# A change to a kernel

A Trainium2 kernel in raw Bass. Each change is traced through the code before it is run; then its result is given, and at the end why.

## The inputs

From the reference program:

~~~python
D_MODEL = 1024
BATCH = 1
SEQ = 1024
DEPTH = 1
CTX_LEN = 256
GRID_W = 64
D_MIX = D_MODEL
HEAD_DIM = 64
D_ATTN = D_MIX // 2
N_Q_HEADS = D_ATTN // HEAD_DIM
N_KV_HEADS = 2
Q_PER_KV = N_Q_HEADS // N_KV_HEADS
D_KV = N_KV_HEADS * HEAD_DIM
D_LRU = D_MIX - D_ATTN
LRU_BLOCKS = 8
LRU_BLOCK = D_LRU // LRU_BLOCKS
CONV_W = 4
CONV_PAD_LEFT = 2
RG_C = 8.0
ROPE_THETA = 10000.0
ROPE_FREQS = HEAD_DIM // 4
Q_BLOCK = 128
D_IN = D_ATTN + 2 * D_KV + 2 * D_LRU
PEER_HEADS = 8
PEER_NKEYS = 128
PEER_N = PEER_NKEYS * PEER_NKEYS
PEER_DKEY = 256
PEER_TOPK = 16
PEER_CHUNK = 128
N_MOD = 6
EPS = 1e-6
kernel_name = "hybrid_rglru_gqa_peer_prefix_dit"
_drawn_inputs = setup_inputs
def setup_inputs(seed: int = 0) -> dict:
    key = jax.random.key(seed)
    ks = jax.random.split(key, 26)
    f32 = jnp.float32
    def nrm(k, shape, scale):
        return jax.random.normal(k, shape, f32) * scale
    def gain(k, n):
        return 1.0 + 0.02 * jax.random.normal(k, (DEPTH, n), f32)
    a0 = jax.random.uniform(ks[25], (DEPTH, 2, D_LRU), f32, 0.9, 0.999)
    rg_lambda = jnp.log(a0) - jnp.log1p(-a0)
    return {
        "x": nrm(ks[0], (BATCH, SEQ, D_MODEL), 1.0),
        "c": nrm(ks[1], (BATCH, D_MODEL), 1.0),
        "ctx": nrm(ks[2], (BATCH, CTX_LEN, D_MODEL), 1.0),
        "c_ctx": nrm(ks[3], (D_MODEL,), 1.0),
        "w_mod": nrm(ks[4], (DEPTH, D_MODEL, N_MOD * D_MODEL), 0.5 * D_MODEL ** -0.5),
        "b_mod": nrm(ks[5], (DEPTH, N_MOD * D_MODEL), 0.01),
        "g_pre_mix": gain(ks[6], D_MODEL),
        "g_post_mix": gain(ks[7], D_MODEL),
        "g_pre_ffn": gain(ks[8], D_MODEL),
        "g_post_ffn": gain(ks[9], D_MODEL),
        "w_in": nrm(ks[10], (DEPTH, D_MODEL, D_IN), D_MODEL ** -0.5),
        "q_norm_g": gain(ks[11], HEAD_DIM),
        "k_norm_g": gain(ks[12], HEAD_DIM),
        "conv_w": nrm(ks[13], (DEPTH, CONV_W, D_LRU), CONV_W ** -0.5),
        "conv_b": nrm(ks[14], (DEPTH, D_LRU), 0.01),
        "rg_wa": nrm(ks[15], (DEPTH, 2, LRU_BLOCKS, LRU_BLOCK, LRU_BLOCK), LRU_BLOCK ** -0.5),
        "rg_ba": nrm(ks[16], (DEPTH, 2, D_LRU), 0.01),
        "rg_wi": nrm(ks[17], (DEPTH, 2, LRU_BLOCKS, LRU_BLOCK, LRU_BLOCK), LRU_BLOCK ** -0.5),
        "rg_bi": nrm(ks[18], (DEPTH, 2, D_LRU), 0.01),
        "rg_lambda": rg_lambda,
        "w_out": nrm(ks[19], (DEPTH, D_MIX, D_MODEL), D_MIX ** -0.5),
        "peer_wq": nrm(ks[20], (DEPTH, D_MODEL, PEER_HEADS * PEER_DKEY), D_MODEL ** -0.5),
        "peer_subkeys": nrm(ks[21], (DEPTH, PEER_HEADS, 2, PEER_NKEYS, PEER_DKEY // 2), (PEER_DKEY // 2) ** -0.5),
        "peer_u": nrm(ks[22], (DEPTH, PEER_N, D_MODEL), D_MODEL ** -0.5),
        "peer_v": nrm(ks[23], (DEPTH, PEER_N, D_MODEL), D_MODEL ** -0.5),
    }
def setup_inputs(seed=0):
    import zlib
    import numpy as np
    out = dict(_drawn_inputs(seed))
    spreads = {}
    factors = {'g_post_ffn': 8.0, 'q_norm_g': 8.0, 'k_norm_g': 8.0, 'rg_ba': 8.0, 'rg_bi': 6.926}
    for name, (base, spread) in spreads.items():
        noise = np.random.default_rng([zlib.crc32(name.encode()), seed]).standard_normal(out[name].shape)
        drawn = base * np.exp(spread * noise) if base else spread * noise
        out[name] = __import__('jax').numpy.asarray(drawn.astype(out[name].dtype))
    for name, factor in factors.items():
        out[name] = (out[name] * factor).astype(out[name].dtype)
    return out
~~~

## The kernel

This version passes the check below. Parts that the changes do not touch are left out, as marked.

~~~python
from contextlib import ExitStack
import numpy as np
import concourse.bass as bass
from concourse import mybir
ALU = mybir.AluOpType
ACT = mybir.ActivationFunctionType
AX = mybir.AxisListType.X
F32 = mybir.dt.float32
U32 = mybir.dt.uint32
P = 128
D = 1024
KT = D // P
# ... lines 13 to 16 left out
HD = 64
NQ, NKV = 8, 2
D_ATTN = NQ * HD
D_KV = NKV * HD
D_LRU = 512
LF = D_LRU // P
# ... lines 23 to 50 left out
OUT_AT, ROWS_AT, HXT_AT, Q_AT = 35, 43, 46, 48
# ... lines 52 to 56 left out
class Chain:
    def __init__(self, eng, sem):
        self.eng, self.sem, self.k = eng, sem, 0
    def step(self, ins):
        self.k += 1
        return ins.then_inc(self.sem, 1)
    def sync(self):
        self.eng.wait_ge(self.sem, self.k)
    def link(self, ins):
        self.step(ins)
        self.sync()
    def link_alone(self, ins, passed):
        self.link(ins)
        self.eng.sem_inc(passed, 1)
def layer(nc, t):
    with ExitStack() as ctx:
        def sb(name, shape, dt=F32):
            return ctx.enter_context(nc.sbuf_tensor(name, shape, dt))
        def sem(name):
            return ctx.enter_context(nc.semaphore(name))
# ... lines 77 to 88 left out
        G1, A2, B2, G2 = (32 * i for i in range(4))
# ... lines 90 to 93 left out
        small = sb("small", [P, 64])
# ... lines 95 to 169 left out
        wo = view(KT * D, KT, D)
        ring = view(RING * D, RING, D)
        xm_new, xm_next, xm_cur, hx_new = (view(D) for _ in range(4))
        mix = pr[:, 0:D]
        sq = pT.rearrange("p t n -> p (t n)")[:, 0:D]
        hxT = view(KT * P, KT, P)
# ... lines 176 to 179 left out
        ff = hxT.rearrange("p t n -> p (t n)")
# ... lines 181 to 183 left out
        tv = pr[:, D:D + 4 * TOPK].rearrange("p (i a k) -> p i a k", i=2, a=2)
# ... lines 185 to 188 left out
        q_tok = pr[:, 0:D]
        q_T = pT[:, 0:8, :]
        oneh = mix.rearrange("p (h k a) -> p h k a", h=4, k=TOPK)
# ... lines 192 to 196 left out
        psum = ctx.enter_context(nc.psum_tensor("psum", [P, 8 * 512], F32))
        def bank(b, n=1):
            return psum[:, 512 * b:512 * (b + n)]
# ... lines 200 to 227 left out
        S = {n: sem(n) for n in (
# ... lines 229 to 231 left out
            "silu_ready", "tanh_c", "g1_ready", "a2_ready", "b2_ready", "g2_ready",
            "modT_ready", "row_out", "modc_ready", "kvl_loaded", "w_q_loaded", "w_z_loaded", "x_loaded", "x_sq",
            "x_var", "x_sd", "xn_ready", "xT_first", "xT_ready", "hT_vec", "hT_act", "qkv_ready", "lru_ready",
            "z_ready", "lz_out", "qk_sq", "qk_var", "qk_sd", "rot_ready", "qkT_ready", "q_staged",
# ... lines 236 to 242 stand in the diff
            "q_out", "qT_ready", "qT_out", "qT_first", "qT_moved", "s_first", "s_ready",  "gate_in", "gate_exp",
            "top_passed", "idx_ready", "xm_moved", "idxT_ready", "idxT_copied", "hot_made", "u_opened",
            "v_opened", "u_used", "v_used",
# ... lines 246 to 254 left out
        def _(sp):
            for i, name in enumerate(("c", "c_ctx")):
                sp.dma_start(ccol[:, i, :], t[name].rearrange("(p t) -> p t", p=P)).then_inc(S["c_loaded"], 16)
            sp.dma_start(bmod[0:1, :], t["b_mod"][:, 0:2 * D]).then_inc(S["bmod_loaded"], 16)
            wmv = t["w_mod"].rearrange("(p t) n -> p t n", p=P)
            for i in range(4):
                dst = (wm_lo, wm_hi)[i // 2][:, 2 * (i % 2):2 * (i % 2) + 2, :]
                sp.dma_start(dst, wmv[:, 2 * i:2 * i + 2, 0:2 * D]).then_inc(S["wm_loaded%d" % i], 16)
# ... lines 263 to 265 left out
            sp.dma_start(acc[0:1, :, :], t["b_mod"][:, 2 * D:6 * D].rearrange("o (i n) -> o i n", i=8))\
# ... lines 267 to 269 left out
            sp.dma_start(w_kvl, w_inv[:, :, D_ATTN:QKV + D_LRU]).then_inc(S["kvl_loaded"], 16)
            sp.dma_start(cosr, t["cos"]).then_inc(S["tab_loaded"], 16)
            sp.dma_start(sinr, t["sin"]).then_inc(S["tab_loaded"], 16)
            for i, name in enumerate(("q_norm_g", "k_norm_g")):
                sp.dma_start(gq[:, i, :], t[name].broadcast_to([P, HD])).then_inc(S["tab_loaded"], 16)
# ... lines 275 to 279 left out
            for h in range(NQ):
                o = (h // 2 + NQ // NKV * (h % 2)) * HD
                sp.dma_start(w_q[:, :, HD * h:HD * h + HD], w_inv[:, :, o:o + HD]).then_inc(S["w_q_loaded"], 16)
# ... lines 283 to 286 left out
            for g, name in ((G1, "g_post_mix"), (A2, "g_pre_ffn"), (G2, "g_post_ffn")):
# ... lines 288 to 310 left out
            def store_l(f):
                sp.wait_ge(S["lru_out"], f + 1)
                sp.dma_start(l_scr[f], hf(f)[:, CTX + GAP:LW]).then_inc(S["lru_stored%d" % (f % 2)], 16)
            wqv = t["wq"].rearrange("(t p) n -> p t n", p=P)
            sp.wait_ge(S["qkv_ready"], NTOK)
            sp.wait_ge(S["lru_ready"], LF * NTOK // 2)
# ... lines 317 to 331 stand in the diff
                sp.dma_start(qc, q_scr[bass.ds(n, 1)].rearrange("o p (j c) -> (o p) j c", j=4))\
                    .then_inc(S["q_loaded"], 16)
                sp.wait_ge(S["out_half"], 2 * n)
                sp.dma_start(lc, l_scr[:, :, bass.ds(n * P, P)].rearrange("f p c -> p f c"))\
                    .then_inc(S["l_loaded"], 16)
            def load_x(n):
                wait(sp, "xm_moved", n)
                sp.dma_start(xm_new, t["xin"][bass.ds(n + NC_, 1)].rearrange("o p d -> (o p) d"))\
                    .then_inc(S["xc_loaded"], 16)
            def store(c):
                sp.wait_ge(S["out_ready"], c + 1)
                sp.dma_start(t["out"][bass.ds(c, 1)].rearrange("o p d -> (o p) d"), ff)\
                    .then_inc(S["out_stored"], 16)
                sp.wait_ge(S["out_stored"], 16 * c + 16)
                sp.sem_inc(S["ff_free"], 1)
            sp.sem_inc(S["ff_free"], 1)
# ... lines 348 to 363 left out
        def _(pool):
            ch = Chain(pool, S["pool_chain"])
            ch.link(nc.gpsimd.memset(ident[:, :], 0.0))
            ch.link(nc.gpsimd.affine_select(out=ident[:, :], in_=ident[:, :], compare_op=ALU.not_equal, fill=1.0,
# ... lines 368 to 375 left out
            ch.link(nc.gpsimd.memset(one_a2[A2:A2 + 1, :], 1.0))
# ... lines 377 to 399 left out
            pool.sem_inc(S["mod_summed"], 1)
# ... lines 401 to 410 left out
            def u_gather(c, j):
                if j % HALF_SLOTS == 0:
                    pool.wait_ge(S["idx_ready"], 2 * c + j // HALF_SLOTS + 1)
                    pool.sem_inc(S["u_opened"], 1)
                freed(c, u_place(c, j))
                gather("u", idx_u, j, slot(c, u_place(c, j)))
            def v_gather(c, j):
                if j == 0:
                    pool.wait_ge(S["idxT_copied"], c + 1)
                    pool.sem_inc(S["v_opened"], 1)
# ... lines 421 to 463 left out
        def _(act):
# ... lines 465 to 468 left out
            def x_norm(m):
                act.wait_ge(S["x_loaded"], 16 * m + 16)
                ch.link(A(junk, xp[:, 0, :], ACT.Square, accum_out=small[:, 0:1]))
                A(junk, xp[:, 1, :], ACT.Square, accum_out=small[:, 1:2]).then_inc(S["x_sq"], 1)
                act.wait_ge(S["x_var"], m + 1)
                A(small[:, 2:4], small[:, 2:4], ACT.Sqrt).then_inc(S["x_sd"], 1)
# ... lines 475 to 481 left out
            def pair(m, latent, more):
                lo = 0 if latent else D_ATTN
                for tt in range(2):
# ... lines 485 to 487 left out
                    A(swp[:, lo:640], psum[:, 2048 + lo:2048 + 640], ACT.Square).then_inc(S["qk_sq"], 1)
                    act.wait_ge(S["qk_var"], n + 1)
                    A(small[:, 16 + lo // HD:26], small[:, 16 + lo // HD:26], ACT.Sqrt).then_inc(S["qk_sd"], 1)
                    if tt and latent and more:
                        x_mod(m + 1, True)
                    if tt and not more:
                        act.wait_ge(S["lruk_ready"], 1)
                        act.wait_ge(S["mod_summed"], 1)
                        gate_r(0)
                    if tt == 0 or latent:
                        for f in range(LF):
# ... lines 499 to 505 left out
                            A(dst, bank(6 + f % 2)[:, 0:256], ACT.Copy).then_inc(S["lz_out"], 1)
# ... lines 507 to 509 left out
                    if latent:
                        act.wait_ge(S["qkT_ready"], n + 1)
                        wait(act, "q_stored", 16 * (n - 2))
                        A(qst, bank(4), ACT.Copy).then_inc(S["q_staged"], 1)
# ... lines 514 to 530 left out
            def gate_r(k):
# ... lines 532 to 534 left out
                A(tr[d], psum[:, 0:LW], ACT.Tanh, scale=0.5, bias=lrub[:, d, 0, k // 2:k // 2 + 1])\
# ... lines 536 to 543 left out
            def gate_i(k):
                d = k % 2
                act.wait_ge(S["gates_i"], k + 1)
                A(ti[d], psum[:, 0:LW], ACT.Tanh, scale=0.5, bias=lrub[:, d, 1, k // 2:k // 2 + 1])\
# ... lines 548 to 557 left out
            def lru_clamp(f):
                for d in range(2):
                    act.wait_ge(S["lru_m"], 2 * f + d + 1)
                    ch.step(A(bv[d], bv[d], ACT.Relu, scale=-1.0))
# ... lines 562 to 565 left out
            def probs(n, h):
                a, b = 44 + h % 2, 46 + h % 2
                act.wait_ge(S["negmax_ready"], n * NQ + h + 1)
                wait(act, "pt_ready", n * ATT_T + 3 * h)
                A(pr, psum[:, score_at(n):score_at(n) + KEYS], ACT.Exp, scale=HD ** -0.5, bias=small[:, a:a + 1],
                  accum_out=small[:, b:b + 1]).then_inc(S["probs_ready"], 1)
            def attention(n, early, cols):
                probs(n, 0)
                for h in range(NQ):
                    for g in range(3):
# ... lines 576 to 578 left out
                        A(pT[:, 4 * g:4 * g + k, :], bank(3 + l % 2 if early else 3)[:, 0:k * P], ACT.Copy)\
                            .then_inc(S["pt_out"], 1)
                    if h + 1 < NQ:
                        probs(n, h + 1)
                    cols(HEAD_EVERY * h + FIRST_T + 3)
                    act.wait_ge(S["pv_ready"], n * NQ + h + 1)
                    o = 64 * (h % 2)
                    pv = bank(5)[0:64, 128 * (h % 2):128 * (h % 2) + 128] if early else bank(3)[0:64, 0:P]
                    A(att[o:o + 64, h // 2, :], pv, ACT.Copy).then_inc(S["att_ready"], 1)
            def post(n, cols):
                cols(OUT_AT + 6)
                if n == 0:
# ... lines 591 to 597 stand in the diff
                act.wait_ge(S["xm_ready"], n + 1)
                A(sq, xm_new, ACT.Square, accum_out=small[:, 48:49]).then_inc(S["xm_sq"], 1)
# ... lines 600 to 609 stand in the diff
                    A(q_tok[:, 512 * (i % 2):512 * (i % 2) + 512], bank(i), ACT.Copy).then_inc(S["q_out"], 1)
                def move_qT(u):
                    cols(QT_AT[u])
                    act.wait_ge(S["qT_ready"], 2 * n + u - 1)
                    if u:
                        act.wait_ge(S["s_ready"], 2 * n + 1)
                    A(q_T, bank(2 * u, 2).rearrange("p (t n) -> p t n", t=8), ACT.Copy).then_inc(S["qT_out"], 1)
                if n == 0:
                    for i in range(4):
                        move_q(i)
                        act.wait_ge(S["qT_first"], i + 1)
                        A(q_T[:, 4 * (i % 2):4 * (i % 2) + 4, :], bank(i).rearrange("p (t n) -> p t n", t=4),
                          ACT.Copy).then_inc(S["qT_moved"], 1)
                    return
                move_q(0)
                move_q(1)
                move_qT(0)
                move_q(2)
                move_q(3)
                move_qT(1)
            def move_weights(c):
                act.wait_ge(S["wT_ready"], c + 1)
                ch.link(A(wT, wT_ps, ACT.Copy))
            def columns(c, lo, hi):
                for j in range(lo, hi):
                    i, n = j // QUADS, QP * (j % QUADS) + j // QUADS
                    act.wait_ge(S["v_used"], c * SLOTS + j + 1 - SELS) if j >= SELS else None
                    A(sel[:, j % SELS, :], hot[:, QP - 1 - i:2 * QP - 1 - i], ACT.Copy, scale=wT[:, n:n + 1])\
# ... lines 638 to 641 left out
            def move_sum(c):
                act.wait_ge(S["v_used"], (c + 1) * SLOTS)
                act.wait_ge(S["ff_free"], c + 1)
                A(ff, ffn, ACT.Copy).then_inc(S["ffn_out"], 1)
            def square_sum(c, s_done):
                act.wait_ge(S["s_ready"], s_done)
                act.wait_ge(S["ffn_out"], c + 1)
                A(sq, ff, ACT.Square, accum_out=small[:, 52:53]).then_inc(S["ffn_sq"], 1)
            def root(c):
                act.wait_ge(S["ffn_var"], c + 1)
                A(small[:, 53:54], small[:, 53:54], ACT.Sqrt).then_inc(S["ffn_sd"], 1)
# ... lines 653 to 664 left out
            def none(b):
                pass
            def move_pT(h, g):
                l, k = 3 * h + g, 4 if g < 2 else 2
                act.wait_ge(S["pt_ready"], l + 1)
                A(pT[:, 4 * g:4 * g + k, :], bank(6 + l % 2)[:, 0:k * P], ACT.Copy).then_inc(S["pt_out"], 1)
            def move_pv(h):
                o = 64 * (h % 2)
                act.wait_ge(S["pv_ready"], h + 1)
                A(att[o:o + 64, h // 2, :], first_pv(h), ACT.Copy).then_inc(S["att_ready"], 1)
# ... lines 675 to 702 left out
            move_pv(NQ - 3)
            lru_roots()
            for h in (NQ - 2, NQ - 1):
                for g in range(3):
# ... lines 707 to 712 stand in the diff
            attention(1, True, none)
            post(1, none)
            act.wait_ge(S["hot_made"], 1)
# ... lines 716 to 719 left out
            for k in range(NX - 2):
# ... lines 721 to 727 left out
                post(k + 2, cols)
# ... lines 729 to 738 left out
        def _(dve):
# ... lines 740 to 743 left out
            ch.link(V.scalar_tensor_tensor(csil, csil, 1.0, ccol, ALU.add, ALU.mult))
            ch.link(V.tensor_scalar(csil, csil, 0.5, None, ALU.mult))
            ch.link(V.tensor_copy(sil32[:, :, 0:2], csil.rearrange("p i t -> p t i")))
            dve.sem_inc(S["silu_ready"], 1)
            def x_norm(m):
                dve.wait_ge(S["x_sq"], m + 1)
                ch.step(V.tensor_scalar(small[:, 2:4], small[:, 0:2], 1.0 / D, EPS, ALU.mult, ALU.add))
                ch.sync()
                dve.sem_inc(S["x_var"], 1)
                dve.wait_ge(S["x_sd"], m + 1)
                ch.link(V.reciprocal(small[:, 4:6], small[:, 2:4]))
                ch.step(V.tensor_scalar(xp[:, 0, :], xp[:, 0, :], small[:, 4:5], None, ALU.mult))
                V.tensor_scalar(xp[:, 1, :], xp[:, 1, :], small[:, 5:6], None, ALU.mult)\
                    .then_inc(S["xn_ready"], 1)
            def x_mod(m, latent):
                sc_, sh_ = (0, 1) if latent else (2, 3)
                dve.wait_ge(S["xT_first"], m + 1)
                for kt in range(KT):
                    ins = V.tensor_scalar(tokens(m)[:, kt, 0:P], psum[:, kt * P:(kt + 1) * P],
                                          modc[:, sc_, kt:kt + 1], modc[:, sh_, kt:kt + 1], ALU.mult, ALU.add)
                ins.then_inc(S["hT_vec"], 1)
            def pair(m, latent, more):
                h0 = 0 if latent else NQ
                lo = h0 * HD
                for tt in range(2):
                    n = 2 * m + tt
                    dve.wait_ge(S["qk_sq"], n + 1)
                    ch.step(V.tensor_copy(v[:, bass.ds(n, 1), :].rearrange("p o d -> p (o d)"),
                                          psum[:, 2048 + 640:2048 + 768]))
                    ch.link(V.tensor_reduce(small[:, 16 + h0:26],
# ... lines 774 to 776 left out
                    dve.sem_inc(S["qk_var"], 1)
# ... lines 778 to 808 left out
                    dve.sem_inc(S["rot_ready"], 1)
# ... lines 810 to 831 left out
            def z_gelu(m):
# ... lines 833 to 835 left out
                dve.sem_inc(S["z_done"], 1)
            def lru_in(k):
                f, d = k // 2, k % 2
                dve.wait_ge(S["lru_a"], k + 1)
                V.scalar_tensor_tensor(bv[d], bv[d], 1.0, tr[d], ALU.add, ALU.mult).then_inc(S["lru_m"], 1)
                dve.wait_ge(S["i_out"], k + 1)
                V.scalar_tensor_tensor(ti[d], ti[d], 1.0, cu(f), ALU.add, ALU.mult).then_inc(S["lru_i"], 1)
            def conv(f):
# ... lines 844 to 848 left out
                dve.sem_inc(S["conv_done"], 1)
# ... lines 850 to 860 left out
            dve.sem_inc(S["modc_ready"], 1)
# ... lines 862 to 893 left out
            dve.sem_inc(S["lruk_ready"], 1)
# ... lines 895 to 897 left out
            def lru_scan(s):
# ... lines 899 to 901 left out
                dve.wait_ge(S["lru_i"], s + 1)
# ... lines 903 to 918 left out
                dve.sem_inc(S["lru_free"], 1)
            def join(f):
                y, g = hf(f)[:, lx], Z[:, f, :]
                if f == LF - 1:
                    ch.link(V.tensor_tensor(lc[:, f, :], y[:, 0:P], hb[:, CTX + GAP:CTX + GAP + P], ALU.add))
                    ch.link(V.scalar_tensor_tensor(lc[:, f, :], lc[:, f, :], 0.5, g[:, 0:P], ALU.mult, ALU.mult))
                    dve.sem_inc(S["lc_first"], 1)
                ch.link(V.tensor_tensor(y, y, hb[:, lx], ALU.add))
                if f < LF - 1:
                    ch.link(V.scalar_tensor_tensor(lc[:, f, :], y[:, 0:P], 0.5, g[:, 0:P], ALU.mult, ALU.mult))
                    dve.sem_inc(S["lc_first"], 1)
                ch.link(V.scalar_tensor_tensor(y, y, 0.5, g, ALU.mult, ALU.mult))
                dve.sem_inc(S["lru_out"], 1)
            def negmax(n, h):
                a = 44 + h % 2
                dve.wait_ge(S["scores_ready"], n * NQ + h + 1)
# ... lines 935 to 937 left out
            def normalise(n, h):
                b = 46 + h % 2
                dve.wait_ge(S["probs_ready"], n * NQ + h + 1)
                ch.link(V.reciprocal(small[:, b:b + 1], small[:, b:b + 1]))
                V.tensor_scalar(pr, pr, small[:, b:b + 1], None, ALU.mult).then_inc(S["probs_normed"], 1)
# ... lines 943 to 952 left out
            def variance(count, at_, sq, var):
                dve.wait_ge(S[sq], count)
                V.tensor_scalar(small[:, at_ + 1:at_ + 2], small[:, at_:at_ + 1], 1.0 / D, EPS,
                                ALU.mult, ALU.add).then_inc(S[var], 1)
            def rstd(count, at_, sd):
                dve.wait_ge(S[sd], count)
                ch.link(V.reciprocal(small[:, at_ + 2:at_ + 3], small[:, at_ + 1:at_ + 2]))
            def top16(lists):
                passed = S["top_passed"]
                def each(op, alone=True):
                    for vals, idx, src, scratch in lists:
                        ch.step(op(vals, idx, src, scratch))
                    if alone:
                        ch.sync()
                        dve.sem_inc(passed, 1)
# ... lines 968 to 972 left out
            def retrieve(n, u, between):
                if n:
                    dve.wait_ge(S["s_ready"], 2 * n + u + 1)
                for j in range(2):
                    if n == 0:
                        dve.wait_ge(S["s_ready" if j else "s_first"], u + 1)
                    dve.sem_inc(S["top_passed"], 1)
# ... lines 980 to 982 left out
                    if j == 1:
                        dve.sem_inc(S["s_used"], 1)
                    for lo, hi, at_, k in ((0, WIDE, 0, TOPK), (WIDE, TOPK, FULL, NARROW)):
                        size = [P, 2, hi - lo, k]
                        ch.step(V.tensor_tensor(
                            pairs[:, :, at_:at_ + (hi - lo) * k].rearrange("p h (a b) -> p h a b", b=k),
                            tv[:, :, 0, lo:hi].unsqueeze(3).broadcast_to(size),
                            tv[:, :, 1, 0:k].unsqueeze(2).broadcast_to(size), ALU.add))
                    ch.sync()
                    dve.sem_inc(S["top_passed"], 1)
# ... lines 993 to 998 left out
                ch.step(V.tensor_scalar(pabu[:, 0], pos, 4, None, ALU.logical_shift_right))
                ch.step(V.tensor_scalar(pabu[:, 1], pos, 2, None, ALU.logical_shift_right))
                ch.step(V.tensor_scalar(low[:, 0], pos, 12, None, ALU.bitwise_and))
                ch.link(V.tensor_scalar(low[:, 1], pos, 3, None, ALU.bitwise_and))
                ch.step(V.scalar_tensor_tensor(pab[:, 0], pabu[:, 1], float(3 * WIDE), pabu[:, 0],
                                               ALU.subtract, ALU.max))
                ch.link(V.scalar_tensor_tensor(selv[:, 0], pos, float(FULL), low[:, 0], ALU.is_lt, ALU.mult))
                ch.link(V.tensor_tensor(pab[:, 1], selv[:, 0], low[:, 1], ALU.add))
                if u == 0:
                    dve.wait_ge(S["s_ready"], 2 * n + 2)
                for p_ in range(2):
# ... lines 1010 to 1015 left out
                    ch.link(V.tensor_reduce(selv[:, p_], oneh, AX, ALU.add))
                ch.link(V.scalar_tensor_tensor(idxf[:, 64 * u:64 * u + 64],
                                               selv[:, 0].rearrange("p h k -> p (h k)"), float(NK),
                                               selv[:, 1].rearrange("p h k -> p (h k)"), ALU.mult, ALU.add))
                ch.link(V.tensor_copy(idx_u[:, 64 * u:64 * u + 64], idxf[:, 64 * u:64 * u + 64]))
                dve.sem_inc(S["idx_ready"], 1)
            def route(n, between):
                retrieve(n, 0, between)
                retrieve(n, 1, lambda: None)
                t3 = top.rearrange("p (h k) -> p h k", k=TOPK)
# ... lines 1026 to 1031 stand in the diff
                fill(MIX_AT + 2)
                rstd(n + 1, 48, "mix_sd")
                dve.wait_ge(S["g1_ready"], n + 1)
                ch.link(V.scalar_tensor_tensor(mix, mix, small[:, 50:51], bank(2, 2), ALU.mult, ALU.mult))
                dve.wait_ge(S["xc_loaded"], 16 * n + 16)
                ch.link(V.tensor_tensor(xm_new, xm_new, mix, ALU.add))
                dve.sem_inc(S["xm_ready"], 1)
                fill(XM_AT)
                variance(n + 1, 48, "xm_sq", "xm_var")
# ... lines 1041 to 1050 stand in the diff
                dve.wait_ge(S["gate_exp"], n + 1)
                ch.link(V.tensor_reduce(small[:, 56:64], g3, AX, ALU.add))
                ch.link(V.reciprocal(small[:, 56:64], small[:, 56:64]))
                ch.link(V.tensor_tensor(g3, g3, small[:, 56:64].unsqueeze(2).broadcast_to([P, PH, TOPK]), ALU.mult))
            def u_slots(c, lo, hi):
                for j in range(lo, hi):
                    r = landed(dve, c, u_place(c, j))
                    V.tensor_tensor_reduce(ring[:, r, :], ring[:, r, :], hx_cur, 1.0, 0.0, ALU.mult, ALU.add,
                                           act_[:, j:j + 1]).then_inc(S["u_used"], 1)
            def weights(c):
                dve.wait_ge(S["u_used"], c * SLOTS + SLOTS)
                ch.link(V.tensor_tensor(gx, act_, act_, ALU.mult))
                ch.link(V.tensor_scalar(gx, gx, GELU_C, 1.0, ALU.mult, ALU.add))
# ... lines 1064 to 1066 left out
                ch.link(V.scalar_tensor_tensor(wt, gx, 1.0, wt, ALU.add, ALU.mult))
                dve.sem_inc(S["w_ready"], 1)
            def finish(c):
                rstd(c + 1, 52, "ffn_sd")
                dve.wait_ge(S["g2_ready"], c + 1)
                ch.link(V.scalar_tensor_tensor(ff, ff, small[:, 54:55], bank(0, 2), ALU.mult, ALU.mult))
                ch.link(V.tensor_tensor(ff, ff, xm_cur, ALU.add))
                dve.sem_inc(S["out_ready"], 1)
# ... lines 1075 to 1079 left out
            def filler(c):
                done = [0]
                def fill(upto):
                    hi = min(upto, SLOTS)
                    u_slots(c, done[0], hi)
                    done[0] = max(done[0], hi)
                return fill
            def none(j):
# ... lines 1088 to 1091 left out
            V.scalar_tensor_tensor(rows[:, :], bank(6, 2), one_a2[:, 0:1], rows[:, :], ALU.add, ALU.mult)\
                .then_inc(S["mod_out"], 1)
            lru_in(1)
            for f in range(LF):
# ... lines 1096 to 1109 left out
                    lru_scan(a)
                    normalise(0, a + 1)
                    lru_scan(a + 1)
                join(f)
# ... lines 1114 to 1120 stand in the diff
            route(0, lambda: None)
            turn_indices(0)
            gates(0)
            fill = filler(0)
            attention(1, fill, IN_FIRST)
            post(1, fill)
            fill(SLOTS)
            weights(0)
            copy(hx_cur, hx_new)
            copy(xm_next, xm_new)
            dve.sem_inc(S["xm_moved"], 1)
            route(1, lambda: None)
            turn_indices(1)
            for k in range(NX - 2):
                fill = filler(k + 1)
                fill(2)
                gates(k + 1)
                attention(k + 2, fill, IN_LOOP)
                post(k + 2, fill)
                fill(SLOTS)
                weights(k + 1)
                copy(hx_cur, hx_new)
                route(k + 2, lambda: variance(k + 1, 52, "ffn_sq", "ffn_var"))
                finish(k)
                copy(xm_cur, xm_next)
                copy(xm_next, xm_new)
                dve.sem_inc(S["xm_moved"], 1)
# ... lines 1148 to 1151 left out
            for c in (NX - 2, NX - 1):
                variance(c + 1, 52, "ffn_sq", "ffn_var")
# ... lines 1154 to 1156 left out
        def _(pe):
# ... lines 1158 to 1160 left out
            def x_transpose(m):
                pe.wait_ge(S["xn_ready"], m + 1)
                for tt in range(2):
                    for kt in range(KT):
                        ins = T(psum[:, tt * D + kt * P:tt * D + (kt + 1) * P], xp[:, tt, kt * P:(kt + 1) * P],
                                ident[:, :])
                    ins.then_inc(S["xT_ready" if tt else "xT_first"], 1)
            def gate(k, g):
                f, d = k // 2, k % 2
                if g == 0 and d == 0:
                    pe.wait_ge(S["conv_done"], f + 1)
# ... lines 1172 to 1175 left out
                for o in range(0, LW, 512):
                    w = min(512, LW - o)
                    ins = M(psum[:, o:o + w], lhsT=bd[:, (2 * d + g) * LF + f, :], rhs=cu(f)[:, o:o + w],
# ... lines 1179 to 1187 left out
            def pair(m, latent, more):
# ... lines 1189 to 1191 left out
                for tt in range(2):
# ... lines 1193 to 1212 left out
                    if tt == 0 or latent:
                        for f in range(LF):
# ... lines 1215 to 1220 left out
                            for kt in range(KT):
                                ins = M(bank(6 + f % 2)[:, 0:256], lhsT=w[:, kt, o:o + P], rhs=hT[:, kt, :],
                                        start=(kt == 0), stop=(kt == KT - 1))
# ... lines 1224 to 1238 left out
            for kt in range(KT):
# ... lines 1240 to 1243 left out
                for g in range(4):
                    ins = M(bank(4)[QP * g:QP * g + QP, :], lhsT=sil32[:, kt, :],
                            rhs=wm(kt)[:, 512 * g:512 * g + 512], start=False, stop=(kt == KT - 1))
# ... lines 1247 to 1254 left out
            pe.wait_ge(S["w_q_loaded"], 16 * NQ)
# ... lines 1256 to 1258 left out
            def turn_probs(h, g):
                l = 3 * h + g
                if g == 0:
                    pe.wait_ge(S["probs_normed"], h + 1)
                    if h == 0:
                        pe.wait_ge(S["mod_out"], 1)
                else:
                    wait(pe, "att_ready", h)
                wait(pe, "pt_out", l - 1)
                for j in range(4 if g < 2 else 2):
                    kt = 4 * g + j
                    ins = T(bank(6 + l % 2)[:, j * P:(j + 1) * P], pr[:, kt * P:(kt + 1) * P], ident[:, :])
                ins.then_inc(S["pt_ready"], 1)
            def values(h):
                pe.wait_ge(S["pt_out"], 3 * h + 3)
                for kt in range(NTOK):
                    ins = M(first_pv(h), lhsT=v[:, kt, 64 * (h % 2):64 * (h % 2) + 64], rhs=pT[:, kt, :],
                            start=(kt == 0), stop=(kt == NTOK - 1))
# ... lines 1277 to 1292 stand in the diff
                    pe.wait_ge(S["q_loaded"], 16 * n + 16)
                    wait(pe, "idxT_copied", n)
                wait(pe, "probs_ready", n * NQ + h)
                o, at_ = 64 * (h % 2), score_at(n)
                for b in range(0, KEYS, 512):
                    w = min(512, KEYS - b)
                    ins = M(psum[:, at_ + b:at_ + b + w], lhsT=qc[o:o + 64, h // 2, :], rhs=kT[o:o + 64, b:b + w],
                            start=True, stop=True)
                ins.then_inc(S["scores_ready"], 1)
            def attention(n, early, fill):
                scores(n, 0)
                for h in range(NQ):
                    fill(HEAD_EVERY * h + FIRST_T)
                    if h + 1 < NQ:
                        scores(n, h + 1)
                    pe.wait_ge(S["probs_normed"], n * NQ + h + 1)
                    if not early:
                        pe.wait_ge(S["att_ready"], n * NQ + h)
                    for g in range(3):
                        fill(HEAD_EVERY * h + FIRST_T + g)
# ... lines 1313 to 1319 left out
                    fill(HEAD_EVERY * h + FIRST_T + 3)
                    if early:
                        wait(pe, "att_ready", n * NQ + h - 1)
                    pv = bank(5)[0:64, 128 * (h % 2):128 * (h % 2) + 128] if early else bank(3)[0:64, 0:P]
                    for kt in range(NTOK):
                        if kt == 8 or early and kt % 4 == 0:
                            pe.wait_ge(S["pt_out"], n * ATT_T + 3 * h + kt // 4 + 1)
                        elif kt == 0:
# ... lines 1328 to 1331 left out
            def spread(b, r, ready):
                for i in range(2):
                    ins = M(bank(b + i), lhsT=ident[r:r + 1, r:r + 1].broadcast_to([1, P]),
                            rhs=rows[r:r + 1, 512 * i:512 * i + 512], start=True, stop=True)
                ins.then_inc(S[ready], 1)
# ... lines 1337 to 1349 stand in the diff
                        for kt in range(KT):
# ... lines 1351 to 1375 stand in the diff
                def turn_q(u):
                    fill(QT_AT[u])
                    pe.wait_ge(S["q_out"], 4 * n + 2 * u + 2)
# ... lines 1379 to 1382 left out
                def compare(u):
                    fill(S_AT[u])
# ... lines 1385 to 1431 left out
            def none(b):
# ... lines 1433 to 1437 left out
            pe.wait_ge(S["lz_out"], LF + 2 * LF * (NTOK // 2 - 1))
            mod_sum()
            gate(1, 1)
# ... lines 1441 to 1458 stand in the diff
            turn_indices(0)
            attention(1, True, none)
            post(1, none)
# ... lines 1462 to 1465 left out
            for k in range(NX - 2):
                done = [LEAD]
                def fill(b):
                    hi = min(LEAD + b // RUN * RUN, SLOTS)
                    v_slots(k, done[0], hi)
                    done[0] = max(done[0], hi)
                attention(k + 2, False, fill)
                post(k + 2, fill)
                fill(SLOTS)
# ... lines 1475 to 1477 left out
                spread(0, G2, "g2_ready")
# ... lines 1479 to 1484 left out
            spread(0, G2, "g2_ready")
            v_slots(NX - 1, G2_AT, SLOTS - RING)
            pe.wait_ge(S["out_ready"], NX - 1)
            spread(0, G2, "g2_ready")
            v_slots(NX - 1, SLOTS - RING, SLOTS)
def _rope_tables():
    f = np.float32
    nf = HD // 4
# ... lines 1493 to 1496 left out
    cos = np.stack([cos, cos], 2).reshape(SEQ, HD)
    sin = np.stack([-sin, sin], 2).reshape(SEQ, HD)
    cos = np.concatenate([np.ones((CTX, HD), f), cos])
    sin = np.concatenate([np.zeros((CTX, HD), f), sin])
    return [np.ascontiguousarray(a.reshape(NTOK, P, HD).transpose(1, 0, 2).astype(f)) for a in (cos, sin)]
def kernel(**inputs):
# ... lines 1503 to 1508 left out
    arrays = {
        "xin": np.concatenate([one["ctx"][0], one["x"][0]]).reshape(NTOK, P, D),
        "c": one["c"].reshape(D), "c_ctx": one["c_ctx"], "w_mod": one["w_mod"][0], "b_mod": one["b_mod"],
# ... lines 1512 to 1517 left out
        "w_out": one["w_out"][0], "wq": one["peer_wq"][0],
# ... lines 1519 to 1530 left out
~~~

## The check

Each version is built for the chip and then run in the instruction-level simulator with its race detector on. The run must end, and the outputs must be finite and agree with the reference within bounds. A version can fail by a data race, a semaphore race, a deadlock, NaN or inf, wrong values, a read of memory that it has not written, or a refusal by the build. The simulator fills memory that was never written with NaN and refuses most reads of bytes that still belong to an earlier tile.

## Change 1, to the kernel above

~~~diff
--- before.py
+++ after.py
@@ -236,7 +236,7 @@
             "ff_free", "s_used", "k_staged", "q_stored", "tab_loaded", "lruw_loaded", "bd_zeroed", "bd_loaded",
             "xl_padded", "conv_done", "gates_r", "gates_i", "r_out", "i_out", "lru_a", "lru_m", "lru_i", "lru_s",
             "lru_free", "lru_out", "lc_first", "lru_stored0", "lru_stored1", "z_sq", "z_tanh", "z_in", "z_done", "lam_abs", "lam_exp",
-            "lruk_ready", "wq_loaded", "wq_last", "wo_loaded",
+            "lruk_ready", "wq_loaded", "wq_last", "wo_first", "wo_loaded", "hx_half", "g1_moved", "hxT_half", "hxT_moved",
             "q_loaded", "l_loaded", "xc_loaded", "scores_ready", "negmax_ready", "probs_ready", "probs_normed",
             "pt_ready", "pt_out", "pv_ready", "att_ready", "out_half", "mix_sq", "mix_var", "mix_sd",
             "xm_ready", "xm_sq", "xm_var", "xm_sd", "hx_ready", "hxT_ready", "hxT_out", "q_ready",
@@ -317,15 +317,30 @@
             sp.wait_ge(S["z_ready"], LF * NX // 2)
             sp.dma_start(wq[:, 0:KT - 1, :], wqv[:, 0:KT - 1, :]).then_inc(S["wq_loaded"], 16)
             sp.dma_start(skT[:], t["subkeys"]).then_inc(S["sub_loaded"], 16)
-            for f in range(LF - 1):
-                store_l(f)
+            def load_wo(kt, loaded):
+                if kt < 4:
+                    for kv in range(NKV):
+                        o = (kv * NQ // NKV + kt) * HD
+                        sp.dma_start(wo[64 * kv:64 * kv + 64, kt, :], t["w_out"][o:o + HD]).then_inc(S[loaded], 16)
+                else:
+                    sp.dma_start(wo[:, kt, :], t["w_out"][kt * P:kt * P + P]).then_inc(S[loaded], 16)
+            sp.wait_ge(S["conv_done"], LF)
+            load_wo(4, "wo_first")
+            sp.wait_ge(S["lru_i"], 4)
+            load_wo(0, "wo_first")
+            store_l(0)
+            load_wo(5, "wo_first")
+            store_l(1)
+            load_wo(6, "wo_first")
+            sp.wait_ge(S["lru_i"], 6)
+            load_wo(1, "wo_first")
+            store_l(2)
+            load_wo(7, "wo_loaded")
+            sp.wait_ge(S["lru_i"], 2 * LF)
+            load_wo(2, "wo_loaded")
+            load_wo(3, "wo_loaded")
             sp.wait_ge(S["gates_i"], 2 * LF)
             sp.dma_start(wq[:, KT - 1, :], wqv[:, KT - 1, :]).then_inc(S["wq_last"], 16)
-            sp.wait_ge(S["lru_i"], 2 * LF)
-            sp.dma_start(wo[:, 4:KT, :], t["w_out"][D_ATTN:D].rearrange("(t p) n -> p t n", p=P))                .then_inc(S["wo_loaded"], 16)
-            for kv in range(NKV):
-                sp.dma_start(wo[64 * kv:64 * kv + 64, 0:4, :],
-                             t["w_out"][256 * kv:256 * kv + 256].rearrange("(t p) n -> p t n", p=HD))                    .then_inc(S["wo_loaded"], 16)
             store_l(LF - 1)
             def load_front(n):
                 sp.wait_ge(S["scores_ready"], NQ * n)
@@ -591,7 +606,8 @@
                     A(small[:, 43:44], one_a2[:, 0:1], ACT.Sqrt)
                 act.wait_ge(S["out_half"], 2 * n + 2)
                 A(sq, psum[:, 0:D], ACT.Square, accum_out=small[:, 48:49]).then_inc(S["mix_sq"], 1)
-                A(mix, psum[:, 0:D], ACT.Copy)
+                if n:
+                    A(mix, psum[:, 0:D], ACT.Copy)
                 act.wait_ge(S["mix_var"], n + 1)
                 A(small[:, 49:50], small[:, 49:50], ACT.Sqrt).then_inc(S["mix_sd"], 1)
                 cols(ROWS_AT)
@@ -600,10 +616,19 @@
                 act.wait_ge(S["xm_var"], n + 1)
                 A(small[:, 49:50], small[:, 49:50], ACT.Sqrt).then_inc(S["xm_sd"], 1)
                 cols(HXT_AT)
-                act.wait_ge(S["hxT_ready"], n + 1)
+                if n:
+                    act.wait_ge(S["hxT_ready"], n + 1)
                 if n >= 3:
                     act.wait_ge(S["ff_free"], n - 1)
-                A(hxT, bank(2, 2).rearrange("p (t n) -> p t n", t=KT), ACT.Copy).then_inc(S["hxT_out"], 1)
+                if n == 0:
+                    act.wait_ge(S["hxT_half"], 1)
+                    A(hxT[:, 0:4, :], bank(2).rearrange("p (t n) -> p t n", t=4), ACT.Copy)\
+                        .then_inc(S["hxT_moved"], 1)
+                    act.wait_ge(S["hxT_ready"], 1)
+                    A(hxT[:, 4:KT, :], bank(3).rearrange("p (t n) -> p t n", t=4), ACT.Copy)\
+                        .then_inc(S["hxT_out"], 1)
+                else:
+                    A(hxT, bank(2, 2).rearrange("p (t n) -> p t n", t=KT), ACT.Copy).then_inc(S["hxT_out"], 1)
                 def move_q(i):
                     cols(Q_AT + 3 * i + 3)
                     act.wait_ge(S["q_ready"], 4 * n + i + 1)
@@ -707,6 +732,9 @@
                     move_pT(h, g)
                 if h + 1 < NQ:
                     probs(0, h + 1)
+                else:
+                    act.wait_ge(S["g1_ready"], 1)
+                    A(ff, bank(2, 2), ACT.Copy).then_inc(S["g1_moved"], 1)
                 move_pv(h)
             post(0, none)
             gates(0)
@@ -1026,6 +1054,26 @@
                 g3 = gate.rearrange("p (h k) -> p h k", k=TOPK)
                 V.tensor_tensor(g3, t3, t3[:, :, 0:1].broadcast_to([P, PH, TOPK]), ALU.subtract)\
                     .then_inc(S["gate_in"], 1)
+            def post_first():
+                dve.wait_ge(S["out_half"], 2)
+                dve.wait_ge(S["g1_moved"], 1)
+                ch.link(V.tensor_tensor(hx_new, psum[:, 0:D], ff, ALU.mult))
+                variance(1, 48, "mix_sq", "mix_var")
+                rstd(1, 48, "mix_sd")
+                dve.wait_ge(S["xc_loaded"], 16)
+                ch.link(V.scalar_tensor_tensor(xm_new, hx_new, small[:, 50:51], xm_new, ALU.mult, ALU.add))
+                dve.sem_inc(S["xm_ready"], 1)
+                dve.wait_ge(S["a2_ready"], 1)
+                ch.step(V.tensor_tensor(hx_new, xm_new, bank(4, 2), ALU.mult))
+                variance(1, 48, "xm_sq", "xm_var")
+                rstd(1, 48, "xm_sd")
+                dve.wait_ge(S["b2_ready"], 1)
+                V.scalar_tensor_tensor(hx_new[:, 0:512], hx_new[:, 0:512], small[:, 50:51], bank(6), ALU.mult, ALU.add)\
+                    .then_inc(S["hx_half"], 1)
+                ch.link(V.scalar_tensor_tensor(hx_new[:, 512:D], hx_new[:, 512:D], small[:, 50:51], bank(7),
+                                               ALU.mult, ALU.add))
+                dve.wait_ge(S["hx_half"], 1)
+                dve.sem_inc(S["hx_ready"], 1)
             def post(n, fill):
                 fill(MIX_AT)
                 variance(n + 1, 48, "mix_sq", "mix_var")
@@ -1041,10 +1089,9 @@
                 fill(XM_AT + 2)
                 rstd(n + 1, 48, "xm_sd")
                 dve.wait_ge(S["a2_ready"], n + 1)
-                ch.link(V.scalar_tensor_tensor(hx_new, xm_new, small[:, 50:51], bank(4 if n == 0 else 2, 2),
-                                               ALU.mult, ALU.mult))
+                ch.link(V.scalar_tensor_tensor(hx_new, xm_new, small[:, 50:51], bank(2, 2), ALU.mult, ALU.mult))
                 dve.wait_ge(S["b2_ready"], n + 1)
-                ch.link(V.tensor_tensor(hx_new, hx_new, bank(6 if n == 0 else 0, 2), ALU.add))
+                ch.link(V.tensor_tensor(hx_new, hx_new, bank(0, 2), ALU.add))
                 dve.sem_inc(S["hx_ready"], 1)
             def gates(n):
                 g3 = gate.rearrange("p (h k) -> p h k", k=TOPK)
@@ -1114,7 +1161,7 @@
                 if f + 1 < LF:
                     negmax(0, a + 2)
                     lru_in(a + 3)
-            post(0, none)
+            post_first()
             copy(hx_cur, hx_new)
             copy(xm_cur, xm_new)
             dve.sem_inc(S["xm_moved"], 1)
@@ -1277,16 +1324,18 @@
                 ins.then_inc(S["pv_ready"], 1)
             def out_first(kt):
                 if kt == 0:
-                    pe.wait_ge(S["wo_loaded"], 48)
                     pe.wait_ge(S["i_out"], 2 * LF)
+                    pe.wait_ge(S["wo_first"], 16 * 7)
+                elif kt in (2, 3, 7):
+                    pe.wait_ge(S["wo_loaded"], 16 * 5)
                 if kt < 4:
                     pe.wait_ge(S["att_ready"], 2 * kt + 2)
                 else:
                     pe.wait_ge(S["lc_first"], kt - 3)
                 for i in range(2):
                     ins = M(bank(i), lhsT=att[:, kt, :] if kt < 4 else lc[:, kt - 4, :],
-                            rhs=wo[:, kt, 512 * i:512 * i + 512], start=(kt == 0), stop=(kt == KT - 1))
-                    if kt == KT - 1:
+                            rhs=wo[:, kt, 512 * i:512 * i + 512], start=(kt == 0), stop=(kt == 3))
+                    if kt == 3:
                         ins.then_inc(S["out_half"], 1)
             def scores(n, h):
                 if h == 0:
@@ -1337,13 +1386,13 @@
             def post(n, fill):
                 fill(OUT_AT)
                 pe.wait_ge(S["att_ready"], n * NQ + NQ)
-                pe.wait_ge(S["wo_loaded"], 48)
+                pe.wait_ge(S["wo_loaded"], 16 * 5)
                 def out(i, kt):
                     return M(bank(i), lhsT=att[:, kt, :] if kt < 4 else lc[:, kt - 4, :],
                              rhs=wo[:, kt, 512 * i:512 * i + 512], start=(kt == 0), stop=(kt == KT - 1))
                 if n == 0:
-                    out_first(3)
-                    out_first(7)
+                    for kt in (2, 7, 3):
+                        out_first(kt)
                 else:
                     pe.wait_ge(S["l_loaded"], 16 * n)
                     for i in range(2):
@@ -1351,25 +1400,38 @@
                             fill(OUT_AT + 3 * i + kt // 3)
                             ins = out(i, kt)
                         ins.then_inc(S["out_half"], 1)
-                spread(2, G1, "g1_ready")
-                fill(ROWS_AT)
                 if n:
+                    spread(2, G1, "g1_ready")
+                    fill(ROWS_AT)
                     pe.wait_ge(S["xm_ready"], n + 1)
-                spread(2 if n else 4, A2, "a2_ready")
-                spread(0 if n else 6, B2, "b2_ready")
+                    spread(2, A2, "a2_ready")
+                    spread(0, B2, "b2_ready")
+                else:
+                    spread(4, A2, "a2_ready")
+                    spread(6, B2, "b2_ready")
                 fill(HXT_AT)
-                pe.wait_ge(S["hx_ready"], n + 1)
                 for kt in range(KT):
+                    if n == 0 and kt == 0:
+                        pe.wait_ge(S["hx_half"], 1)
+                    elif kt == 0 or n == 0 and kt == 4:
+                        if kt:
+                            ins.then_inc(S["hxT_half"], 1)
+                        pe.wait_ge(S["hx_ready"], n + 1)
                     ins = T(psum[:, 1024 + kt * P:1024 + (kt + 1) * P], hx_new[:, kt * P:(kt + 1) * P], ident[:, :])
                 ins.then_inc(S["hxT_ready"], 1)
                 fill(Q_AT)
-                pe.wait_ge(S["hxT_out"], n + 1)
+                if n:
+                    pe.wait_ge(S["hxT_out"], n + 1)
+                else:
+                    pe.wait_ge(S["hxT_moved"], 1)
                 pe.wait_ge(S["wq_loaded"], 16)
                 pe.wait_ge(S["wq_last"], 16)
                 pe.wait_ge(S["sub_loaded"], 16)
                 def q(i):
                     for kt in range(KT):
                         fill(Q_AT + 3 * i + kt // 3)
+                        if n == 0 and i == 0 and kt == 4:
+                            pe.wait_ge(S["hxT_out"], 1)
                         ins = M(bank(i), lhsT=hxT[:, kt, :], rhs=wq[:, kt, 512 * i:512 * i + 512],
                                 start=(kt == 0), stop=(kt == KT - 1))
                     ins.then_inc(S["q_ready"], 1)
@@ -1441,18 +1503,25 @@
             gate(2, 0)
             pe.wait_ge(S["mod_out"], 1)
             for s in range(2 * LF):
+                if s == NQ - 2:
+                    out_first(0)
                 if s + 1 < 2 * LF:
                     scores(0, s + 1)
-                for g in range(3):
-                    turn_probs(s, g)
+                turn_probs(s, 0)
+                turn_probs(s, 1)
+                if s == NQ - 2:
+                    out_first(4)
+                    out_first(5)
+                turn_probs(s, 2)
                 if s + 2 < 2 * LF:
                     gate(s + 2, 1)
                 if s == NQ - 1:
+                    pe.wait_ge(S["probs_ready"], NQ)
+                    spread(2, G1, "g1_ready")
                     out_first(6)
                 values(s)
                 if s == NQ - 2:
-                    for kt in (0, 1, 2, 4, 5):
-                        out_first(kt)
+                    out_first(1)
                 if s + 3 < 2 * LF:
                     gate(s + 3, 0)
             post(0, none)
~~~

### Trace

1. Hunks in order.
- Semaphores: adds `wo_first`, `hx_half`, `g1_moved`, `hxT_half`, `hxT_moved`.
- SP: `wo` is loaded per `kt`, behind `conv_done`, `lru_i` and `store_l`; `wq[:, KT-1]` moves after these loads.
- ACT `post`: no `mix` copy at n = 0.
- ACT `post`: `hxT` copied in halves from banks 2 and 3 at n = 0.
- ACT: new copy of `bank(2, 2)` into `ff` at h = 7.
- DVE: new `post_first`; `post` loses its n = 0 banks; `post_first()` replaces `post(0, none)`.
- PE `out_first`: new `wo` waits, `stop` and `out_half` at kt = 3.
- PE `post`: order 2, 7, 3; G1 spread skipped at n = 0; split waits around the transposes and `q(0)`.
- PE head loop: `out_first` calls moved; G1 spread at s = 7.

2. DMA counts. `load_wo` issues two DMAs for kt < 4, one otherwise. `wo_first`: kt 4 (1), 0 (2), 5 (1), 6 (1), 1 (2) = 7, so 112 = `16 * 7`. `wo_loaded`: 7 (1), 2 (2), 3 (2) = 5, so 80 = `16 * 5`. Both waits are totals, so no partial count satisfies them. PE order is 0, 4, 5, 1, 6, 2, 7, 3; kt 0 comes first and waits for all of `wo_first`, which covers 4, 5, 1, 6.

3. Rows. Old: partition 64·kv + p, tile t, held `w_out` row 256·kv + 64·t + p. New: `kv * NQ // NKV` is (kv·8)//2 = 4·kv, so o = 256·kv + 64·kt. For kt = 5 the old rows were 512 + 128 = 640; new `kt * P` = 640. The layouts agree.

4. Do the earlier loads overwrite live bytes? All of `wo` used to wait on `lru_i >= 8`, so it shares bytes with LRU buffers. The new guards are: tile 4 after `conv_done` 4; tile 0 after `lru_i` 4; tiles 5, 6, 7 after `lru_out` 1, 2, 3 (inside `store_l`); tile 1 after `lru_i` 6; tiles 2, 3 after `lru_i` 8. `lru_i` 2f + 2 marks the last DVE read of `cu(f)`, itself behind `i_out`, hence behind the PE gates reading `cu(f)`. With LW above 1280 floats and tiles of 1024, tile 0 would span `cu(1)`, tile 1 `cu(1..2)`, tile 2 `cu(2..3)`; the guards are no weaker than that layout needs. Tiles 5 to 7 do not wait for the `hf(f)` stores to complete, nor did the old load for tiles 4 to 7. The views that fix the overlap are left out.

5. Can SP block PE in a cycle? `out_first(0)` at s = 6 needs `wo_first`, thus `lru_i` 6 and `lru_out` 2, and `i_out >= 8`. `gate(7, 1)` is issued at s = 5 (s + 2 < 8), so ACT has what `gate_i(7)` needs before PE blocks. ACT's position of `gate_i(7)` is left out; PE's own wait for it previously stood at the end of s = 6. `join(1)` follows `normalise(0, 3)`, early. `lc_first >= 3` for `out_first(6)` comes from `join(2)`, after `normalise(0, 5)`. `wo_loaded` needs `lru_out` 3 and `lru_i` 8, neither needing PE `post`. No cycle appears in the printed lines.

6. Banks 0, 1 at s = 6. The gates write `psum[:, 0:LW]`. The last gates are `gate(7, 0)` at s = 4 and `gate(7, 1)` at s = 5; `i_out >= 8` orders ACT's last read before the `start=True` matmul. `scores(0, 7)` now follows `out_first(0)`; `turn_probs` uses banks 6, 7, so scores at n = 0 must avoid banks 0 to 2, which the gates occupy, and with KEYS = 1280 take three banks of 3 to 5. `first_pv` is left out. Each of banks 0 and 1 gets one `start`, first, and `stop` on kt = 3, last; `out_half` reaches 2.

7. G1 spread into banks 2, 3 at s = 7. Bank 2 was last read by `gate_i(7)`, ordered by `i_out`. Bank 3 held scores, read by `probs(0, 7)`: `pe.wait_ge(S["probs_ready"], NQ)` closes it, and `negmax` precedes `probs` through `negmax_ready`. `rows` is ready by `mod_out`. `g1_ready` still gains one per n.

8. The `ff` copy. ACT waits `g1_ready` 1 after `move_pT(7, 2)`; PE issues the spread after `turn_probs(7, 2)`, which waits only `pt_out` 22 and `att_ready` 7, both earlier on ACT. During the copy PE writes banks 0, 1 and `first_pv(7)`. A bank conflict needs `first_pv` in bank 2 or 3; bank 3 is filled by scores, and the gates leave only the tail of bank 2. Per the Trainium skill, "PSUM — Partial Sum Buffer", two engines on one bank and quadrant collide even at disjoint columns; in bank 2 it would have collided with the gates' reads already. `ff` aliases `hxT`; an earlier tenant of those bytes is left out.

9. `post_first` against ACT. DVE reads `psum[:, 0:D]` after `out_half` 2, with no wait on `mix_sq`. ACT runs `A(sq, psum[:, 0:D], ACT.Square, ...)` after the same `out_half >= 2`. Nothing orders the two: `variance(1, 48, "mix_sq", ...)` comes after the multiply. Both start on the same increments, on banks 0 and 1, all quadrants. The same skill page states that a ScalarE read against a VectorE read of one bank and quadrant raises the collision, with wrong data for the readers. Formerly both reads (Square, Copy) were on ACT, and DVE read only `mix`. This pair is new and unordered on every schedule.

10. Rest of `post_first`. `ff` is written before `g1_moved`. `ch.step` writing `hx_new` from `bank(4, 2)` is synchronised by the `ch.link` in `rstd`. The earlier read of `hx_new` was linked. The algebra matches: (out·G1)·rstd + x, then (xm·A2)·rstd + B2. Each op has at most one PSUM input. `small[:, 48:49]` is rewritten by ACT after `xm_ready`, which follows the variance through `mix_sd`. Spreads into banks 4 to 7 follow `att_ready` 8, behind all `move_pT` and `move_pv`.

11. Halves. `ins.then_inc(S["hxT_half"], 1)` lands on the kt = 3 transpose. Transposes 0 to 3 write bank 2 after `hx_half`, which follows `g1_moved`. ACT reads bank 2 while PE writes bank 3: different banks. ACT's write to `hxT` follows DVE's read of `ff` through `xm_ready`. `q(0)` writes bank 0 after `hxT_moved`, well behind both reads in step 9; kt = 4 waits `hxT_out`. DVE `copy(hx_cur, hx_new)` follows the link and the `hx_half` wait. These close.

12. Weighing. Counts, rows and values hold; the aliasing in step 4 and ACT's order in step 5 rest on lines left out. The one fault shown by printed lines is step 9: ACT and DVE read banks 0 and 1 with no ordering, a PSUM bank conflict. Both accesses are reads, so the simulated values would be right if the detector ignores read pairs; the skill counts such pairs as collisions. Forecast: a data race there.

Verdict before the run: it fails with a data race (chance of passing: 42 in 100).

### Result

The version failed with a data race.

~~~text
PsumBankConflict: PSUM bank conflict (core 0): DVE READ(psum) and the earlier Activation READ(psum) both use PSUM bank 0, partitions 0-31, and nothing orders them: the earlier instruction is Activation instruction #228 and engine DVE is only synchronized with Activation instructions through #226.
Prior Instruction I-9238 : ACT Activation wait:S[out_half]>=2 out=[dt.float32@arena_set+27384:[[30200, 128], [1, 1024]], dt.float32@small_set+48:[[64, 128], [1, 1]]] in=[dt.float32@psum_set:[[4096, 128], [1, 1024]], 0, 1, 0] func=ActivationFunctionType.Square  update:S[mix_sq]++1
Current Instruction I-12859 : DVE TensorTensor wait:S[g1_moved]>=1 out=[dt.float32@arena_set+22528:[[30200, 128], [1, 1024]]] in=[dt.float32@psum_set:[[4096, 128], [1, 1024]], dt.float32@arena_set+23552:[[30200, 128], [1, 1024]]] op=AluOpType.mult  update:S[vec_chain]++1
~~~

## Trying a fix

Step 9 found it: ACT #228 is the `Square` at `out_half` 2, I-12859 is `post_first`'s multiply, and DVE knows ACT only through #226. `variance`, which waits for `mix_sq`, must precede the multiply, so that both banks' reads are ordered.

~~~diff
--- before.py
+++ after.py
@@ -1058,6 +1058,6 @@
                 dve.wait_ge(S["out_half"], 2)
                 dve.wait_ge(S["g1_moved"], 1)
+                variance(1, 48, "mix_sq", "mix_var")
                 ch.link(V.tensor_tensor(hx_new, psum[:, 0:D], ff, ALU.mult))
-                variance(1, 48, "mix_sq", "mix_var")
                 rstd(1, 48, "mix_sd")
                 dve.wait_ge(S["xc_loaded"], 16)
~~~

`mix_sq` rises when `Square` completes, so DVE's later multiply is ordered behind it. `Square` needs only `out_half`, so the wait adds no cycle, and the `Sqrt` that may now overlap the multiply touches only `small`. All counts stay. The remaining risk is a fault hidden so far: a tenant of the bytes of `hx_new` or `ff` in left-out lines, or something in the split halves, whose printed waits close. Chance of passing: 77 in 100.

The patched version passed the check.

The run confirms that `variance` ahead of the multiply closes the conflict and that no second fault follows in the simulator; the patched version was not run on a chip. This cures the fault. It gives up only the overlap of the multiply with ACT's `Square`, which was the fault itself. The `out_half` wait kept in `post_first` is now implied, since the `Square` waits for it.

## Why change 1 failed

Two engines may not access one PSUM bank and quadrant unordered, reads against reads included; the message and the Trainium skill, "PSUM — Partial Sum Buffer", agree on this. Before the change both reads of `psum[:, 0:D]` at this point were on ACT, and DVE read the SBUF copy `mix`. A chip would be harmed wherever the two reads overlap in time: that page reports a collision error and mostly wrong data for colliding readers.

The trace in hindsight. Step 9 decided it; the result settles step 12's doubt about read pairs. Step 9's "Both start on the same increments" omits DVE's wait on `g1_moved`, which does not cover the `Square`. Steps 4, 5, 6 and 8 rested on left-out lines or guesses (`wo` aliasing, LW, KEYS, `gate_i(7)`, `score_at`, `first_pv`); the patched version keeps those lines and passed, so in the simulator they are clear.

To carry over. When a change removes a PSUM-to-SBUF copy so that a second engine reads the PSUM bank directly, check that a semaphore orders that read against the first engine's accesses to the same bank and quadrant; a common wait on the producing matmul does not order two readers.
